# A change to a kernel

A Trainium2 kernel in raw Bass. Each change is traced through the code before it is run; then its result is given, and at the end why.

## The inputs

From the reference program:

~~~python
D_MODEL = 2048
BATCH = 1
SEQ = 256
DEPTH = 2
N_MEM = 256
EPS = 1e-6
SC_WIDTH = 1024
SC_KERNEL = 3
SSD_HEADS = 32
SSD_HEAD_DIM = 64
SSD_WIDTH = SSD_HEADS * SSD_HEAD_DIM
SSD_STATE = 128
SSD_GROUPS = 4
SSD_CONV = 4
SSD_CHUNK = 128
SSD_CONV_DIM = SSD_WIDTH + 2 * SSD_GROUPS * SSD_STATE
DT_MIN = 0.001
DT_MAX = 0.1
MLA_HEADS = 16
MLA_Q_RANK = 768
MLA_KV_RANK = 512
MLA_NOPE = 128
MLA_ROPE = 64
MLA_V = 128
MLA_WIDTH = MLA_HEADS * MLA_V
ROPE_THETA = 10000.0
Q_BLOCK = 128
MEM_HEADS = 4
MEM_HEAD_DIM = 128
MEM_WIDTH = MEM_HEADS * MEM_HEAD_DIM
EVEN_SPLITS = (SC_WIDTH, SC_WIDTH, SC_WIDTH, SC_WIDTH,
               SSD_WIDTH, SSD_CONV_DIM, SSD_HEADS, MEM_WIDTH, MEM_WIDTH)
EVEN_IN = sum(EVEN_SPLITS)
EVEN_OUT = SC_WIDTH + SSD_WIDTH + MEM_WIDTH
ODD_SPLITS = (MLA_Q_RANK, MLA_KV_RANK, MLA_ROPE, MLA_WIDTH, MEM_WIDTH, MEM_WIDTH)
ODD_IN = sum(ODD_SPLITS)
ODD_OUT = MLA_WIDTH + MEM_WIDTH
DEPTH_2 = 1
CHUNK = 64
N_MIXERS = 4
D_FF = 4 * D_MODEL
LRU_C = 8.0
def setup_inputs(seed=0):
    out = dict(first_inputs(seed))
    for name, value in second_inputs(seed + 1).items():
        if name != "x":
            out[name + "_2"] = value
    return out
def setup_inputs(seed=0):
    import zlib
    import numpy as np
    out = dict(_drawn_inputs(seed))
    spreads = {}
    factors = {'mem_norm_w': 8.0,
     'ssd_conv_b': 4.463,
     'norm1_w': 4.374,
     'mla_q_norm_w': 8.0,
     'mla_kv_norm_w': 6.811,
     'norm2_2': 3.304,
     'final_norm_2': 2.883,
     'ret_gn_gain_2': 5.112}
    for name, (base, spread) in spreads.items():
        noise = np.random.default_rng([zlib.crc32(name.encode()), seed]).standard_normal(out[name].shape)
        drawn = base * np.exp(spread * noise) if base else spread * noise
        out[name] = __import__('jax').numpy.asarray(drawn.astype(out[name].dtype))
    for name, factor in factors.items():
        out[name] = (out[name] * factor).astype(out[name].dtype)
    return out
~~~

## The kernel

This version passes the check below. Parts that the changes do not touch are left out, as marked.

~~~python
from contextlib import ExitStack
import numpy as np
import concourse.bass as bass
from concourse import mybir
P = 128
T = 256
D = 2048
EPS = 1e-6
AHEAD = 2
HALF = 8
F32 = mybir.dt.float32
F32R = mybir.dt.float32r
# ... lines 13 to 21 left out
LOG_EXP, EXP_TANH = "natural_log_exp_and_others", "exp_and_others"
# ... lines 23 to 51 left out
CONST = {}
# ... lines 53 to 56 left out
NCONST = _at
class Count:
# ... lines 59 to 62 left out
    def slot(self, j, n):
        assert self.per % n == 0
        return (self.first + j) % n
    def half(self, j, h, lead=0):
        return self.i * (2 * self.per) + (2 * (self.first + j) + h + 1 + lead)
# ... lines 68 to 70 left out
def build(nc, streams, w_dt, vecs, consts, mla_mask, ret_tab, ret_decay, pos, x, mem, out):
    ctx = ExitStack()
    with ctx:
        def sb(name, shape, dt=F32):
            return ctx.enter_context(nc.sbuf_tensor(name, shape, dt))
        def sem(name):
            return ctx.enter_context(nc.semaphore(name))
        NB = 2
        raw = sb("raw", [P, 4, 16, 128])
        w_hi = sb("w_hi", [P, 4, 8, 128], F32R)
        w_lo = sb("w_lo", [P, 4, 8, 128], F32R)
        hs = sb("hs", [P, 16, 2, T], F32R)
        ys = sb("ys", [P, 20, 2, T], F32R)
        lat = sb("lat", [P, 10, 2, T], F32R)
        xT = sb("xT", [P, 16, T])
        kv = sb("kv", [P, 2048])
        half = sb("half", [P, NB, T])
# ... lines 88 to 90 left out
        con = sb("con", [P, NCONST])
        GEN = 4610
        gen = sb("gen", [P, GEN])
        pj = ctx.enter_context(nc.psum_tensor("pj", [P, 2, 512], F32))
        mx = ctx.enter_context(nc.psum_tensor("mx", [P, 6, 512], F32))
        kv_spill = nc.dram_tensor("kv_spill", [2, P, 2048], F32).ap()
        x_spill = nc.dram_tensor("x_spill", [P, 16 * T], F32).ap()
        ident, ones, upto, after = (con[:, CONST[n][0]:CONST[n][1]] for n in ("ident", "ones", "upto", "after"))
        keys = kv[:, 0:1024].rearrange("p (n t) -> p n t", n=4)
        values = kv[:, 1024:2048].rearrange("p (m c) -> p m c", m=2)
        xflat = xT[:].rearrange("p a b -> p (a b)")
        def V(name, k=0):
            a = VEC[name][0] + k
            return vec[:, a:a + 1]
        def carve(start, sizes):
            views, at = [], start
            for n in sizes:
                if at < GEN and at + n > GEN:
                    at = GEN
                views.append(gen[:, at:at + n] if at + n <= GEN else xflat[:, at - GEN:at - GEN + n])
# ... lines 111 to 113 left out
        outs_per = {"mem": 6, "ret_a": 10, "ret_b": 10, "gate_out": 8, "out0": 4, "out1": 4, "ret_out_a": 4, "ret_out_b": 4, "mla": 10}
        first_panel, first_out = {}, {}
        p0 = o0 = 0
        for name in ORDER:
            first_panel[name], first_out[name] = p0, o0
            sizes, n = PHASES[name]
            p0 += len(sizes) * n
            o0 += outs_per.get(name, len(sizes)) * n
        def panels(name, i=0):
            return Count(first_panel[name], len(PHASES[name][0]) if PHASES[name][1] > 1 else 0, i)
        def outputs(name, i=0):
            return Count(first_out[name], outs_per.get(name, len(PHASES[name][0])) if PHASES[name][1] > 1 else 0, i)
# ... lines 126 to 131 left out
        def part(name, i, j, h):
            c, n = panels(name, i), size_ahead(name, j)
# ... lines 134 to 136 left out
            return c, j + AHEAD, 2 * c.slot(j + AHEAD, 2) + h, k if h else 0, max(n, k + 1) if h else min(n, k)
        def by_rows(name, j):
            return name in ("mem", "ret_a", "ret_b") and 4 <= j < 8
        def weights(name, j, c, p, s, h, a, b):
            if by_rows(name, j):
                return [raw[:, c.slot(p, 4)].rearrange("p (t k) c -> p t (k c)", t=4)[:, :, 256 * h:256 * h + 256]] + [
                    w[:, s].rearrange("p (t k) c -> p t (k c)", t=4) for w in (w_hi, w_lo)]
            return raw[:, c.slot(p, 4), a:b, :], w_hi[:, s, 0:b - a, :], w_lo[:, s, 0:b - a, :]
        def cut(j, n):
            return n // 2 if j >= 2 and n <= HALF else HALF
        loaded = [sem(f"weights_loaded{s}") for s in range(4)]
        hi_ready = sem("weights_hi_ready")
        split_ready = sem("weights_split_ready")
        half_started = sem("half_started")
# ... lines 151 to 158 stand in the diff
            mix_ready ydiag_ready xs_ready xs_rows xdt_ready state_ready state_copied yoff_ready
            eq_lhs eq_logits eq_ready z_tanh mz_tanh ssd_gated ssd_squares ssd_summed ssd_y y_ssd_hi y_ssd mem_scores
            mem_shift mem_probs mem_scaled_probs mem_pt mem_pt_copied mem_pv y_mem pos_loaded
            angle_ready sin_ready mask_loaded latent_ready latent_squares lat_ready krope_ready
            rope_turned qk_ready mla_vt mla_vrow mla_scores mla_shift mla_probs mla_probs_scaled
            mla_pt mla_pt_copied mla_pv mla_tanh y_mla ret_tab_loaded decay_loaded decay_used ret_qk
            ret_scores ret_pv ret_o ret_vcent ret_squares ret_summed ret_tanh y_ret y_up
            fin_scale fin_rows fin_act fin_dve out_done""".split()
        S = {n: sem(n) for n in names}
        block = ctx.enter_context(nc.Block())
        total_panels = p0
        def run(engine, name, body, first=0):
# ... lines 171 to 179 left out
        NORM = {"ssd": 0, "b_latent": 4, "kv": 5, "q": 6, "b_final": 7, "b_ret": 8, "ret_a": 9, "ret_b": 13, "b_mlp": 17,
                "b_out": 18}
        RES = ["gate_out", "out0", "out1", "ret_out_a", "ret_out_b"] + [f"down{b}" for b in range(FF_BLOCKS)]
        RES = {n: 16 * k for k, n in enumerate(RES)}
        LAST = f"down{FF_BLOCKS - 1}"
        NEXT = {"out0": ([None], "norm1"), "out1": ([None, "final"], "final_norm1_2"), "ret_out_b": ([None], "norm2_2"),
                LAST: ([None], None)}
# ... lines 187 to 192 stand in the diff
        nv, ny, nt, rstd_sq = carve(1794, [256, 256, 256, 256])
        ny2, nt2, nv2 = carve(1024, [516, 516, 516])
        rstd_final, = carve(4352, [258])
        rstd = wdt[:].rearrange("p a b -> p (a b)")[:, 0:258]
        ss, var4, rs4, tmp4 = small[:, 0:4], small[:, 4:8], small[:, 8:12], small[:, 12:16]
        mstat = small[:, 16:24]
        pstat = small[:, 24:48]
# ... lines 200 to 204 left out
        wd = lat[:].rearrange("p a b c -> p (a b c)")[:, 0:2048].rearrange("p (k c) -> p k c", k=16)
# ... lines 206 to 211 left out
        state, eqx, mo_s, xdte = r0, r1, bT, gen[:, 1032:1544]
# ... lines 213 to 232 left out
        sg_r = gen[:, 1024:2048].rearrange("p (a t) -> p a t", a=4)
        sq_r = gen[:, 0:1024].rearrange("p (a t) -> p a t", a=4)
        v_sum, v_mean = small[:, 208:210], small[:, 216:218]
        up_t = carve(0, [256, 256, 256, 256])
        def fin_bank(g):
            return mx[:, g] if g < 6 else pj[:, g - 6]
        @block.sync
        def _(sp):
            def load(name, i, j, reused=True):
                c = panels(name, i)
                sizes = PHASES[name][0]
                a, b = 128 * sum(sizes[:j]), 128 * sum(sizes[:j + 1])
                if reused:
                    sp.wait_ge(split_ready, c.half(j - 4, 1))
                if by_rows(name, j):
                    columns = streams[name][i, :, 8192:16384].rearrange("p (t k) -> p t k", t=4)
                    sp.dma_start(raw[:, c.slot(j, 4)].rearrange("p (t k) c -> p t (k c)", t=4),
                                 columns[:, :, 512 * (j - 4):512 * (j - 4) + 512]).then_inc(loaded[c.slot(j, 4)], 16)
# ... lines 251 to 261 stand in the diff
                    load_rest = 0
                run(sp, name, lambda i: [load(name, i, j) for j in range(count)], load_rest)
            for r in range(2):
                sp.wait_ge(S["fin_act"], 2 * r + 2)
                sp.wait_ge(S["fin_dve"], 2 * r + 2)
                sp.dma_start(out[0, 128 * r:128 * r + 128], rows[:, r]).then_inc(S["out_done"], 16)
            sp.wait_ge(S["out_done"], 32)
        @block.gpsimd
        def _(pool):
# ... lines 271 to 276 stand in the diff
            run(pool, "mem", spill)
            pool.wait_ge(S["x_tile"], 16)
            pool.dma_start(x_spill, xflat).then_inc(S["x_spilled"], 16)
            pool.wait_ge(S["x_spilled"], 16)
            pool.wait_ge(S["ssd_gated"], 8)
            pool.dma_start(xflat[:, 0:2048], x_spill[:, 0:2048]).then_inc(S["x_loaded"], 16)
            pool.wait_ge(S["x_loaded"], 16)
# ... lines 284 to 286 left out
            pool.dma_start(kv[:], kv_spill[0]).then_inc(S["kv_loaded"], 16)
# ... lines 288 to 295 left out
            def mla_body(i):
                pool.wait_ge(evacuated, outputs("mla", i)(2, 1 + NB))
# ... lines 298 to 311 left out
            pool.wait_ge(S["kv_loaded"], 16)
        @block.scalar
        def _(act):
            A = nc.scalar.activation
            def split(name, i, j, h):
                it = part(name, i, j, h)
                if it:
                    c, p, s, a, b = it
                    act.wait_ge(loaded[c.slot(p, 4)], c.filled(p))
                    if h == 0 or (name in ("out0", "out1") and j % 2 == 0) or (by_rows(name, j) and j < 7):
                        act.wait_ge(half_started, c.half(p - 2, h, 1))
                    w, hi, lo = weights(name, j + AHEAD, c, p, s, h, a, b)
                    A(hi, w, ACT.Copy).then_inc(hi_ready, 1)
            def copy_half(name, i, o, weight=1):
                c = outputs(name, i)
                act.wait_ge(output_ready, c(o, 1))
                A(half[:, c.slot(o, NB)], pj[:, c.slot(o, NB), 0:T], ACT.Copy).then_inc(half_copied, weight)
            def rows_out(name, i, r, dst, scale=1.0, sums=None):
                O = outputs(name, i)
                act.wait_ge(output_ready, O(4 + r, 1))
                A(dst, pj[:, O.slot(4 + r, NB)], ACT.Copy, scale=scale, accum_out=sums).then_inc(half_copied, 1)
                act.drain().then_inc(evacuated, 1)
            def rsqrt(k, v, y, weight=1):
                nc.scalar.preload_act_table_set(LOG_EXP)
                act.wait_ge(S["var_ready"], k)
# ... lines 337 to 351 stand in the diff
                A(rs4[:, 2 * k:2 * k + 2], rs4[:, 2 * k:2 * k + 2], ACT.Exp, scale=-0.5).then_inc(S[rsqrt_], 1)
# ... lines 353 to 371 stand in the diff
                    if j < 4:
# ... lines 373 to 390 stand in the diff
                mem_body(i)
            def gate_body(i):
                for j in range(4):
                    if j == 1:
                        act.wait_ge(evacuated, outputs("gate", i)(0, 1 + NB))
                        A(th_g, z_g, ACT.Tanh, scale=0.5).then_inc(S["gate_tanh"], 1)
                    split("gate", i, j, 0)
# ... lines 398 to 401 left out
            A(dtl[0:64], mx[0:64, 1], ACT.Copy).then_inc(S["dt_copied"], 1)
# ... lines 403 to 417 left out
            def residual(name, ppo):
                gains, column_gain = NEXT.get(name, ([], None))
                def body(i):
                    for j in range(len(PHASES[name][0])):
# ... lines 422 to 426 left out
                        if j % ppo == ppo - 1:
                            if gains:
                                act.wait_ge(S["x_tile"], i * 4 + (RES[name] + o + 1))
                            for k, gain in enumerate(gains):
                                ins = A(sq[k][o % 2], xT[:, i * 4 + o], ACT.Square, scale=dyn(gain, i, o))
                                if k == len(gains) - 1:
                                    ins.then_inc(S["x_square"], 1)
                            if column_gain:
                                A(hs[:, i * 4 + o, 0], xT[:, i * 4 + o], ACT.Copy,
# ... lines 436 to 439 left out
            def mem_exp(c, heads, scores, probs, vh, values_):
                for u in range(heads):
                    A(vh[u].rearrange("p (m c) -> p m c", m=2), values_(u), ACT.Copy)
# ... lines 443 to 447 left out
            def ssd_body(i):
                O = outputs("ssd", i)
                M = Count(0, 1, i)
                for j in range(12):
                    if 2 <= j <= 7:
                        w = VEC["ssd_conv"][0] + 5 * (j - 2)
                        act.wait_ge(evacuated, O(j - 1, 1 + NB))
# ... lines 455 to 462 left out
                    if j == 5:
                        act.wait_ge(S["mem_pt"], M(0, 1))
                        A(pt_s, mx[:, 4], ACT.Copy).then_inc(S["mem_pt_copied"], 1)
                    if j == 5:
                        act.wait_ge(S["cb_ready"], i * 1 + 1)
                        A(brow, mx[:, 0, 256:384], ACT.Copy).then_inc(S["brow_ready"], 1)
# ... lines 469 to 471 left out
                    if j >= 8:
                        act.wait_ge(evacuated, O(j - 1, 1 + NB))
                        A(sz[:, j - 8], cp[j % 2][:, 3:259], ACT.Tanh, scale=0.5).then_inc(S["z_tanh"], 1)
                    if j == 10:
                        act.wait_ge(S["state_ready"], i * 1 + 1)
                        A(state, mx[:, 5], ACT.Copy).then_inc(S["state_copied"], 1)
# ... lines 478 to 489 left out
                    if j == 11:
                        nc.scalar.preload_act_table_set(EXP_TANH)
                        act.wait_ge(evacuated, O(11, 1 + NB))
                        A(th0, cv0, ACT.Tanh, scale=0.5).then_inc(S["mz_tanh"], 1)
                    split("ssd", i, j, 1)
                for n in range(4):
                    act.wait_ge(S["ssd_y"], i * 4 + n + 1)
                    A(ys[:, i * 4 + 4 + n, 0], xs[:, n], ACT.Copy).then_inc(S["y_ssd_hi"], 1)
# ... lines 498 to 523 left out
            def memq_body(i):
                O = outputs("memq", i)
# ... lines 526 to 535 left out
                act.wait_ge(evacuated, O(3, 1 + NB))
                A(mt_m, mz_m, ACT.Tanh, scale=0.5).then_inc(S["mz_tanh"], 1)
                for u in range(2):
                    act.wait_ge(S["mem_pt"], M(u, 1))
                    A(pt_m[:, 512 * u:512 * u + 512], mx[:, 2 + u], ACT.Copy).then_inc(S["mem_pt_copied"], 1)
                split("memq", i, 3, 1)
            act.wait_ge(S["kv_loaded"], 16)
            run(act, "memq", memq_body)
            def mla_body(i):
                O = outputs("mla", i)
                for j in range(8):
# ... lines 547 to 555 left out
                    if j == 7:
                        act.wait_ge(S["mla_vt"], i * 1 + 1)
                        A(vrow_, mx[:, 2], ACT.Copy).then_inc(S["mla_vrow"], 1)
                        act.wait_ge(S["mla_pt"], i * 1 + 1)
                        A(pt_.rearrange("p (u c) -> p u c", u=2), mx[:, 3:5, 0:384],
                          ACT.Copy).then_inc(S["mla_pt_copied"], 1)
# ... lines 562 to 572 left out
                act.wait_ge(evacuated, O(8, 2 + NB))
# ... lines 574 to 576 left out
            def ret_body(name, first):
                def body(i, opening=False):
                    O = outputs(name, i)
                    for j in range(12):
                        if j == 9:
                            act.wait_ge(S["ret_pv"], i * 1 + (first + 1))
                            o_psum = mx[:, 3:5].rearrange("p b c -> p (b c)")
                            A(gen[:, 0:1024], o_psum, ACT.Square).then_inc(S["ret_squares"], 1)
                            A(kv[:, 0:1024], o_psum, ACT.Copy).then_inc(S["ret_o"], 1)
                        if j >= 9:
                            n = j - 9
                            act.wait_ge(evacuated, O(j - 3, 1 + NB))
# ... lines 589 to 601 left out
                    act.wait_ge(evacuated, O(9, 1 + NB))
# ... lines 603 to 623 left out
            for g in range(1, 8, 2):
                act.wait_ge(S["fin_rows"], g + 1)
                A(rows[:, g // 4, 512 * (g % 4):512 * (g % 4) + 512], fin_bank(g), ACT.Copy,
                  scale=rstd[:, 256 + g // 4:257 + g // 4]).then_inc(S["fin_act"], 1)
        @block.vector
        def _(dve):
            v = nc.vector
            TT, TS, STT = v.tensor_tensor, v.tensor_scalar, v.scalar_tensor_tensor
            def split(name, i, j, h):
                it = part(name, i, j, h)
                if it:
                    c, p, s, a, b = it
                    dve.wait_ge(hi_ready, c.half(p, h))
                    w, hi, lo = weights(name, j + AHEAD, c, p, s, h, a, b)
                    TT(lo, w, hi.bitcast(F32), ALU.subtract).then_inc(split_ready, 1)
            def evac(name, i, o, dst, weight=1, scale=None, via=None):
                c = outputs(name, i)
                dve.wait_ge(half_copied, c(o, 1))
                k = c.slot(o, NB)
                if scale is None:
                    TT(dst, pj[:, k, T:2 * T], half[:, k], ALU.add).then_inc(evacuated, weight)
                else:
                    via = dst if via is None else via
                    TT(via, pj[:, k, T:2 * T], half[:, k], ALU.add)
                    dve.drain()
                    TT(dst, via, scale, ALU.mult).then_inc(evacuated, weight)
            def hi_lo(dst, src):
                dve.drain()
                v.tensor_copy(dst[0], src)
                dve.drain()
                return TT(dst[1], src, dst[0].bitcast(F32), ALU.subtract)
            def newton(vv, y, t, out_, s=1.0):
# ... lines 656 to 659 left out
                TS(t, t, -0.5, 1.5, ALU.mult, ALU.add)
# ... lines 661 to 664 left out
            def variance(k, bank, n, vv, a=0, b=T):
                dve.wait_ge(S["stat_ready"], k)
                TS(vv, mx[:, bank, a:b], 1.0 / n, EPS, ALU.mult, ALU.add).then_inc(S["var_ready"], 1)
            def inverse_rms(k, bank, n, vv, y, t, out_, a=0, b=T):
                variance(k, bank, n, vv, a, b)
                dve.wait_ge(S["rsqrt_ready"], k)
                newton(vv, y, t, out_)
            v.nop().then_inc(evacuated, NB)
            def row_variance(k, squares, var):
                dve.wait_ge(S[squares], 1)
                TS(var4[:, 2 * k:2 * k + 2], ss[:, 2 * k:2 * k + 2], 1.0 / D, EPS, ALU.mult,
                   ALU.add).then_inc(S[var], 1)
# ... lines 677 to 724 stand in the diff
            v.memset(wd[:, :, 64:128].bitcast(F32), 0.0)
            dve.wait_ge(S["dt_split"], 1)
            TT(wd[:, :, 32:64], wdt[:], wd[:, :, 0:32].bitcast(F32), ALU.subtract).then_inc(S["dt_split"], 1)
            a, b, c = (vec[:, VEC[n][0]:VEC[n][1]] for n in ("final", "norm1_2", "final_norm1_2"))
            TT(c, a, b, ALU.mult)
            a_v = VEC["ssd_conv"][0]
            TS(vec[:, a_v:a_v + 30 * GROUPS], vec[:, a_v:a_v + 30 * GROUPS], 0.5, None, ALU.mult)
            def gate_body(i):
# ... lines 733 to 741 left out
                dve.wait_ge(S["gate_tanh"], i * 1 + 1)
                STT(out=s_g, in0=th_g, scalar=1.0, in1=z_g, op0=ALU.add, op1=ALU.mult)
# ... lines 744 to 749 left out
                TS(a_g, u_g[:, 0:256], tap(0), None, ALU.mult)
                dve.drain()
                STT(out=e_g, in0=u_g[:, 1:257], scalar=tap(1), in1=a_g, op0=ALU.mult, op1=ALU.add)
                dve.drain()
                STT(out=a_g, in0=u_g[:, 2:258], scalar=tap(2), in1=e_g, op0=ALU.mult, op1=ALU.add)
# ... lines 755 to 758 left out
                STT(out=e_g, in0=a_g, scalar=0.5, in1=b_g, op0=ALU.mult, op1=ALU.mult)
                dve.drain()
                TT(a_g, e_g, s_g, ALU.mult)
                hi_lo((ys[:, i, 0], ys[:, i, 1]), a_g).then_inc(S["y_gate"], 1)
            run(dve, "gate", gate_body)
            zt, mn, ex, den, s1, zz, pp, tt = dtw
            def dt_in():
                dve.wait_ge(S["dt_logits"], 1)
                b0 = VEC["dt_bias"][0]
                TT(zt, mx[:, 0, 0:64].rearrange("p (c h) -> p c h", c=2),
                   vec[:, b0:b0 + 32].unsqueeze(1).to_broadcast([P, 2, 32]), ALU.add)
                dve.drain()
                TS(tt, zt, -1.0, None, ALU.mult)
                dve.drain()
                TT(mn, zt, tt, ALU.min).then_inc(S["dt_exp_in"], 1)
            def dt_out():
                dve.wait_ge(S["dt_exp"], 1)
                TS(den, ex, 2.0, None, ALU.add)
# ... lines 777 to 783 left out
                TS(pp, zz, 1.0 / 15, None, ALU.mult)
                dve.drain()
                for k in (13, 11, 9, 7, 5, 3):
                    STT(out=pp, in0=pp, scalar=1.0 / k, in1=zz, op0=ALU.add, op1=ALU.mult)
# ... lines 788 to 795 left out
            def residual(name, ppo, opp=1, x_all=None):
# ... lines 797 to 801 left out
                def body(i):
                    def column(gain, o):
                        return vec[:, bass.ds(i * 4 + (VEC[gain][0] + o), 1)]
                    for j in range(len(PHASES[name][0])):
# ... lines 806 to 818 left out
                        if j % ppo == ppo - 1 and gains:
# ... lines 820 to 822 left out
                            if column_gain:
                                dve.wait_ge(S["h_hi"], i * 4 + (SQ[name] + o + 1))
                                STT(out=hs[:, i * 4 + o, 1], in0=xT[:, i * 4 + o], scalar=column(column_gain, o),
                                    in1=hs[:, i * 4 + o, 0].bitcast(F32), op0=ALU.mult,
                                    op1=ALU.subtract).then_inc(S["h_ready"], 1)
# ... lines 828 to 877 left out
            def ssd_body(i):
# ... lines 879 to 882 left out
                def conv(n):
                    src, t3, t2 = cp[n % 2], cv[n % 2], th[n % 2]
# ... lines 885 to 901 left out
                def seg_rhs(r):
                    if r >= 2:
                        dve.wait_ge(S["seg_ready"], i * 4 + r - 1)
                    TT(rr[r % 2].rearrange("p (h q) -> p h q", h=4),
                       da[:, r // 2, bass.ds(i * 8 + 4 * (r % 2), 4)].unsqueeze(2).to_broadcast([P, 4, 128]),
                       upto.unsqueeze(1).to_broadcast([P, 4, 128]), ALU.mult).then_inc(S["seg_rhs"], 1)
# ... lines 908 to 916 left out
                for j in range(12):
# ... lines 918 to 927 left out
                    if j == 5:
                        dve.wait_ge(S["seg_ready"], i * 4 + 3)
                        TT(r0.rearrange("p (h d) -> p h d", h=8),
                           da[:, 1, bass.ds(i * 8, 8)].unsqueeze(2).to_broadcast([P, 8, 64]),
                           ones[:, 0:64].unsqueeze(1).to_broadcast([P, 8, 64]), ALU.mult).then_inc(S["eq_lhs"], 1)
                    if j == 5:
                        dve.wait_ge(S["brow_ready"], i * 1 + 1)
                        TT(cbm.rearrange("p (c q) -> p c q", c=2), mx[:, 0, 0:256].rearrange("p (c q) -> p c q", c=2),
                           upto.unsqueeze(1).to_broadcast([P, 2, 128]), ALU.mult).then_inc(S["cb_taken"], 1)
# ... lines 937 to 994 left out
                hi_lo((ys[:, i, 0], ys[:, i, 1]), cv1).then_inc(S["y_mem"], 1)
# ... lines 996 to 1000 left out
                for n in range(4):
                    dve.wait_ge(S["y_ssd_hi"], i * 4 + n + 1)
                    TT(ys[:, i * 4 + 4 + n, 1], xs[:, n], ys[:, i * 4 + 4 + n, 0].bitcast(F32),
                       ALU.subtract).then_inc(S["y_ssd"], 1)
# ... lines 1005 to 1034 left out
            TS(ang, ang, pi, -pi, ALU.min, ALU.max).then_inc(S["angle_ready"], 1)
# ... lines 1036 to 1060 left out
            hi_lo((lat[:, 0:4, 0], lat[:, 0:4, 1]), lraw[:, 0:4]).then_inc(S["lat_ready"], 1)
# ... lines 1062 to 1093 left out
            def mla_body(i):
                for j in range(8):
                    if j == 5:
# ... lines 1097 to 1103 left out
                        TS(pstat[:, 0:4], pstat[:, 0:4], -MLA_SCALE, None, ALU.mult).then_inc(S["mla_shift"], 1)
# ... lines 1105 to 1164 left out
            def ret_body(name, first):
                def body(i, opening=False):
# ... lines 1167 to 1193 left out
                    for j in range(12):
# ... lines 1195 to 1203 left out
                        if j == 8:
                            dve.wait_ge(half_copied, outputs(name, i)(5, 1))
# ... lines 1206 to 1279 left out
        def _(pe):
            mm = nc.tensor.matmul
            def panel(name, i, j, pieces, before={}, mid={}, late=()):
                c, O = panels(name, i), outputs(name, i)
                s = 2 * c.slot(j, 2)
# ... lines 1285 to 1287 left out
                pe.wait_ge(split_ready, c.half(j, 0))
                for o, moving, at, opens, closes, weight in pieces:
                    k = O.slot(o, NB)
                    if opens:
                        pe.wait_ge(evacuated, O(o, 1))
                    order = [t for t in range(len(moving)) if t not in late] + list(late)
                    for t in order:
# ... lines 1295 to 1297 left out
                        if h and u == 0:
                            pe.wait_ge(split_ready, c.half(j, 1))
# ... lines 1300 to 1303 left out
                        ins = mm(pj[:, k], w_hi[:, s + h, u], m, start=opens and t == 0, stop=False)
                        if u == 0 and not (h and late):
                            ins.then_inc(half_started, 1 if h else started)
                        ins = mm(pj[:, k, 0:T], w_lo[:, s + h, u], m[:, 0], start=False,
                                 stop=closes and t == order[-1])
                    if late:
                        ins.then_inc(half_started, 1)
                    if closes:
                        ins.then_inc(output_ready, weight)
            def tiles(src, a, b):
                return [src[:, k] for k in range(a, b)]
            def whole(name, i, j, src, before={}, mid={}, o=None):
                panel(name, i, j, [(j if o is None else o, tiles(src, 0, 16), 0, True, True, 1)], before, mid)
            def row_panel(name, i, j, src):
                c, O = panels(name, i), outputs(name, i)
                s = 2 * c.slot(j, 2)
# ... lines 1320 to 1324 left out
                pe.wait_ge(split_ready, c.half(j, 0))
                for n, (r, u) in enumerate(order):
                    h, k = u // 2, 4 * (j - 4) + u
                    if n == 2 + 2 * (not opens):
                        pe.wait_ge(split_ready, c.half(j, 1))
                    if opens and u == 0:
                        pe.wait_ge(evacuated, O(4 + r, 1))
                    bank = pj[:, O.slot(4 + r, NB)]
                    x_hi, x_lo = (src[:, k, q, 128 * r:128 * r + 128] for q in range(2))
                    hi, lo = (w[:, s + h].rearrange("p (t k) c -> p t k c", t=4)[:, :, u % 2] for w in (w_hi, w_lo))
                    ins = mm(bank, x_hi, hi, start=opens and u == 0, stop=False)
                    if n in (0, 6 if opens else 4):
                        ins.then_inc(half_started, 1)
                    mm(bank, x_hi, lo, start=False, stop=False)
                    ins = mm(bank, x_lo, hi, start=False, stop=closes and u == 3)
                    if closes and u == 3:
                        ins.then_inc(output_ready, 1)
            def transpose_to(dst, src):
                return nc.tensor.transpose(dst, src, ident)
# ... lines 1344 to 1381 stand in the diff
                ins = mm(mx[:, 1], wd[:, k], hs[:, k], start=k == 0, stop=k == 15)
            ins.then_inc(S["dt_raw"], 1)
            def dt_rows():
                pe.wait_ge(S["dt_copied"], 1)
                for r in range(2):
                    a = 128 * r
                    mm(mx[:, 0, 32 * r:32 * r + 32], dtl[0:64, a:a + 128], ident[0:64, 0:32], start=True, stop=False)
                    mm(mx[:, 0, 32 * r:32 * r + 32], dtl[0:64, a:a + 128], ident[0:64, 32:64], start=False,
                       stop=False)
                    ins = mm(mx[:, 0, 32 * r:32 * r + 32], dtl[0:64, T + a:T + a + 128], ident[0:64, 0:32],
                             start=False, stop=True)
                ins.then_inc(S["dt_logits"], 1)
            def gate_out_body(i):
                for j in range(4):
                    pieces = [(2 * j + u, tiles(ys, 0, 8), 8 * u, True, True, 1) for u in range(2)]
# ... lines 1397 to 1401 left out
            mm(mx[:, 1, 0:32], after, da[:, 0], start=True, stop=True).then_inc(S["dte_logits"], 1)
            def residual(name, ppo, src, before, done=0, late=()):
                def body(i, begin=0, last_tiles=()):
                    for j in range(begin, len(PHASES[name][0])):
                        n = PHASES[name][0][j]
                        a = (j % ppo) * n
                        panel(name, i, j, [(j // ppo, tiles(src, a, a + n), 0, j % ppo == 0, j % ppo == ppo - 1, 1)],
                              {t - a: w for t, w in before.items() if a <= t < a + n},
                              late=last_tiles if j == 0 else ())
                if done or late:
                    body(0, done, late)
                run(pe, name, body, int(bool(done or late)))
            def two_panels(name, src, cut_, wait):
                c, O = panels(name, 0), outputs(name, 0)
                def some(j, a, b):
                    s, k = 2 * c.slot(j, 2), O.slot(j, NB)
                    for t in range(a, b):
                        h, u = t // HALF, t % HALF
                        if u == 0:
                            pe.wait_ge(split_ready, c.half(j, h))
                        ins = mm(pj[:, k], w_hi[:, s + h, u], src[:, t], start=t == 0, stop=False)
                        if j == 0 and u == 0:
                            ins.then_inc(half_started, 1)
                        if j == 1 and t == cut_:
                            ins.then_inc(half_started, 2)
                        ins = mm(pj[:, k, 0:T], w_lo[:, s + h, u], src[:, t, 0], start=False, stop=t == 15)
                    if b == 16:
                        ins.then_inc(output_ready, 1)
                for j in range(2):
                    pe.wait_ge(evacuated, O(j, 1))
# ... lines 1432 to 1435 left out
            def square_sum(ready, n=1, rows=False, columns=True):
                pe.wait_ge(S["acc_ready"], ready)
                for k in range(n):
                    if rows:
                        for r in range(2):
                            ins = mm(mx[:, k, T + r:T + r + 1], acc[k][:, 128 * r:128 * r + 128], ones[:, 0:1],
                                     start=True, stop=True)
                    if columns:
# ... lines 1444 to 1460 left out
            def ssd_body(i):
                O = outputs("ssd", i)
                M = Count(0, 1, i)
                def seg(r):
# ... lines 1465 to 1467 left out
                    mm(mx[:, 1 + r % 2], after, rr[r % 2], start=True, stop=True).then_inc(S["seg_ready"], 1)
# ... lines 1469 to 1476 left out
                def scores():
                    pe.wait_ge(evacuated, O(0, 1 + NB))
# ... lines 1479 to 1485 left out
                def stat():
                    pe.wait_ge(S["ssd_summed"], i * 1 + 1)
                    mm(mx[:, 5, 0:T], ones, ssq[:, 0], start=True, stop=True).then_inc(S["stat_ready"], 1)
                for j in range(12):
# ... lines 1490 to 1520 left out
                    if j == 9:
# ... lines 1522 to 1524 left out
                        mm(mx[:, 5], brow, xdte, start=True, stop=True).then_inc(S["state_ready"], 1)
# ... lines 1526 to 1544 left out
            def memq_body(i):
                O = outputs("memq", i)
                M = Count(4, 2, i)
                for j in range(4):
                    whole("memq", i, j, hs)
                    if j == 2:
                        pe.wait_ge(evacuated, O(1, 1 + NB))
# ... lines 1552 to 1559 left out
            pe.wait_ge(S["kv_loaded"], 16)
            run(pe, "memq", memq_body)
            def mla_body(i):
                O = outputs("mla", i)
                kv_t, q_t = tiles(lat, 0, 4), tiles(lat, 4, 10)
                for j in range(8):
# ... lines 1566 to 1578 left out
                    if j in (5, 6):
                        u = j - 5
                        pe.wait_ge(evacuated, O(5 + u, 1 + NB))
# ... lines 1582 to 1605 left out
            def ret_body(name, first):
                def body(i, opening=False):
                    def stat():
                        pe.wait_ge(S["ret_summed"], i * 1 + (first + 1))
                        mm(mx[:, 5, 0:T], ones, sq_r[:, 0], start=True, stop=True).then_inc(S["stat_ready"], 1)
# ... lines 1611 to 1659 left out
            pe.wait_ge(evacuated, Count(first_out[LAST])(16, NB))
# ... lines 1661 to 1707 left out
        elif name in ("ret_a", "ret_b"):
# ... lines 1709 to 1712 left out
        elif name in ("ret_out_a", "ret_out_b"):
# ... lines 1714 to 1733 left out
    for name, src in (("mem_norm", "mem_norm_w"), ("norm0", "norm0_w"), ("norm1", "norm1_w"), ("final", "final_norm_w"),
                      ("norm1_2", "norm1_2"), ("norm2_2", "norm2_2"), ("final_2", "final_norm_2"),
                      ("final_norm1_2", "final_norm_w"),
                      ("q_norm", "mla_q_norm_w"), ("kv_norm", "mla_kv_norm_w"), ("gn_gain", "ret_gn_gain_2"),
                      ("ssd_norm", "ssd_norm_w")):
# ... lines 1739 to 1751 left out
def _constants():
    k, q = np.arange(P)[:, None], np.arange(P)[None, :]
    con = np.zeros((P, NCONST), np.float32)
# ... lines 1755 to 1770 left out
def kernel(**inputs):
# ... lines 1772 to 1774 left out
    con, mask, tab, decay = _constants()
# ... lines 1776 to 1789 left out
~~~

## The check

Each version is built for the chip and then run in the instruction-level simulator with its race detector on. The run must end, and the outputs must be finite and agree with the reference within bounds. A version can fail by a data race, a semaphore race, a deadlock, NaN or inf, wrong values, a read of memory that it has not written, or a refusal by the build. The simulator fills memory that was never written with NaN and refuses most reads of bytes that still belong to an earlier tile.

## Change 1, to the kernel above

~~~diff
--- before.py
+++ after.py
@@ -151,8 +151,9 @@
         output_ready = sem("output_ready")
         half_copied = sem("half_copied")
         evacuated = sem("evacuated")
-        names = """mem_rows x_rows tables mem_squares mem_var mem_rsqrt mem_scaled x_squares x_var x_rsqrt x_scaled
-            transposed part_hi part_taken kv_spilled kv_free kv_loaded gate_tanh
+        names = """mem_rows0 mem_rows1 mem_rows2 mem_rows3 x_rows tables mem_squares mem_var mem_rsqrt mem_diag mem_row
+            x_squares x_var x_rsqrt x_diag x_row transposed part_hi part_taken x_turned x_copied x_normed x_hi h0_ready
+            keys_ready kv_spilled kv_free kv_loaded gate_tanh
             y_gate dt_split dt_raw dt_copied dt_logits dt_exp_in dt_exp dt_ready dte_logits dte_ready x_tile x_square
             x_spilled x_loaded acc_ready stat_ready var_ready rsqrt_ready h_hi h_ready conv_begun
             conv_done conv_tanh bc_ready cb_ready cb_taken brow_ready seg_rhs seg_ready decay_ready
@@ -187,6 +188,12 @@
         SQ = {n: 16 * k for k, n in enumerate(NEXT)}
         rows = gen[:, 0:4096].rearrange("p (r c) -> p r c", r=2)
         mem_rows = xflat.rearrange("p (r c) -> p r c", r=2)
+        diag = gen[:, 4096:4352]
+        x_norm = gen[:, 0:4096].rearrange("p (a t) -> p a t", a=16)
+        H0, at_ = {}, 0
+        for i_, j_, n_ in [(0, 6, 3), (0, 7, 3)] + [(1, k, 1) for k in range(4)] + [(1, k, 2) for k in range(4, 7)]:
+            H0[i_, j_] = range(at_, at_ + n_)
+            at_ += n_
         z_g, c_g, v_g, b_g, th_g, u_g, a_g, e_g, s_g = carve(0, [256] * 5 + [260] + [256] * 3)
         res = carve(0, [256, 256])
         sq, acc = [carve(512, [256, 256]), carve(1536, [256, 256])], carve(1024, [256, 256])
@@ -251,11 +258,21 @@
                     return
                 sp.dma_start(raw[:, c.slot(j, 4), 0:sizes[j], :].rearrange("p t c -> p (t c)"),
                              streams[name][i, :, a:b]).then_inc(loaded[c.slot(j, 4)], 16)
-            sp.dma_start(mem_rows, mem.rearrange("b (r p) c -> p (b r) c", p=P)).then_inc(S["mem_rows"], 16)
+            def mem_columns(c):
+                sp.dma_start(mem_rows[:, :, 512 * c:512 * c + 512],
+                             mem.rearrange("b (r p) c -> p (b r) c", p=P)[:, :, 512 * c:512 * c + 512]
+                             ).then_inc(S[f"mem_rows{c}"], 16)
             for name in ORDER:
                 count = len(PHASES[name][0])
                 if name == "mem":
-                    for j in range(count):
+                    mem_columns(0)
+                    load(name, 0, 0, False)
+                    for c in range(1, 4):
+                        mem_columns(c)
+                    load(name, 0, 1, False)
+                    load(name, 0, 2, False)
+                    sp.dma_start(rows, x.rearrange("b (r p) c -> p (b r) c", p=P)).then_inc(S["x_rows"], 16)
+                    for j in range(3, count):
                         load(name, 0, j, j >= 4)
                     load_rest = 1
                 else:
@@ -271,6 +288,7 @@
             pool.nop().then_inc(S["kv_free"], 1)
             def spill(i):
                 pool.wait_ge(evacuated, outputs("mem", i)(5, 1 + NB))
+                pool.wait_ge(S["keys_ready"], i * 1 + 1)
                 pool.dma_start(kv_spill[i], kv[:]).then_inc(S["kv_spilled"], 16)
                 pool.wait_ge(S["kv_spilled"], i * 16 + 16)
                 pool.nop().then_inc(S["kv_free"], 1)
@@ -337,15 +355,14 @@
                 A(y, v, ACT.Ln)
                 act.drain()
                 A(y, y, ACT.Exp, scale=-0.5).then_inc(S["rsqrt_ready"], weight)
+            act.dma_start(con[:], consts).then_inc(S["tables"], 16)
             act.dma_start(vec[:], vecs).then_inc(S["tables"], 16)
-            act.dma_start(con[:], consts).then_inc(S["tables"], 16)
             act.dma_start(wdt[:], w_dt).then_inc(S["tables"], 16)
-            act.dma_start(rows, x.rearrange("b (r p) c -> p (b r) c", p=P)).then_inc(S["x_rows"], 16)
+            nc.scalar.preload_act_table_set(LOG_EXP)
             def row_square(k, src, r):
-                junk = hs[:, 8 * k + 4 * r:8 * k + 4 * r + 4].rearrange("p a b c -> p (a b c)")
+                junk = lat[:, 4 * r:4 * r + 4].rearrange("p a b c -> p (a b c)")
                 A(junk, src[:, r], ACT.Square, accum_out=ss[:, 2 * k + r:2 * k + r + 1])
             def row_rsqrt(k, var, rsqrt_):
-                nc.scalar.preload_act_table_set(LOG_EXP)
                 act.wait_ge(S[var], 1)
                 A(rs4[:, 2 * k:2 * k + 2], var4[:, 2 * k:2 * k + 2], ACT.Ln)
                 act.drain()
@@ -353,19 +370,18 @@
             def hi_columns(g, dst, w):
                 act.wait_ge(S["transposed"], g + 1)
                 for u in range(2):
-                    c = 2 * (g % 8) + u
+                    c = 2 * g + u
                     A(dst[:, c, 0], mx[:, g % 6, T * u:T * (u + 1)], ACT.Copy, scale=V(w, c)).then_inc(S["part_hi"], 1)
-            act.wait_ge(S["mem_rows"], 16)
-            for r in range(2):
-                row_square(0, mem_rows, r)
-            act.drain().then_inc(S["mem_squares"], 1)
-            row_rsqrt(0, "mem_var", "mem_rsqrt")
-            for s in range(4):
-                act.wait_ge(loaded[s // 2], 16)
+            def first_split(s):
+                if s % 2 == 0:
+                    act.wait_ge(loaded[s // 2], 16)
                 A(w_hi[:, s], raw[:, s // 2, HALF * (s % 2):HALF * (s % 2) + HALF], ACT.Copy).then_inc(hi_ready, 1)
             act.wait_ge(S["tables"], 48)
             for g in range(8):
                 hi_columns(g, ys, "mem_norm")
+                if g in (1, 7):
+                    first_split(g // 4 * 2)
+                    first_split(g // 4 * 2 + 1)
             def mem_body(i):
                 for j in range(8):
                     split("mem", i, j, 0)
@@ -373,18 +389,24 @@
                         copy_half("mem", i, j)
                     if j == 7:
                         for r in range(2):
-                            rows_out("mem", i, r, values[:, r])
+                            rows_out("mem", i, r, values[:, r], rs4[:, r:r + 1])
                     split("mem", i, j, 1)
                     if i == 0 and j < 2:
+                        row_square(0, mem_rows, j)
+                        if j == 1:
+                            act.drain().then_inc(S["mem_squares"], 1)
+                    if i == 0 and j == 2:
+                        row_rsqrt(0, "mem_var", "mem_rsqrt")
+                    if i == 0 and j in (2, 3):
                         act.wait_ge(S["x_rows"], 16)
-                        row_square(1, rows, j)
-                        if j == 1:
+                        row_square(1, rows, j - 2)
+                        if j == 3:
                             act.drain().then_inc(S["x_squares"], 1)
-                    if i == 0 and j == 2:
+                    if i == 0 and j == 4:
                         row_rsqrt(1, "x_var", "x_rsqrt")
-                    if i == 1 and j < 4:
-                        hi_columns(16 + 2 * j, hs, "norm0")
-                        hi_columns(17 + 2 * j, hs, "norm0")
+                    for c in H0.get((i, j), ()):
+                        act.wait_ge(S["x_normed"], c + 1)
+                        A(hs[:, c, 0], x_norm[:, c], ACT.Copy).then_inc(S["x_hi"], 1)
                     if i == 1 and j == 4:
                         A(wd[:, :, 0:32], wdt[:], ACT.Copy).then_inc(S["dt_split"], 1)
             for i in range(2):
@@ -677,48 +699,67 @@
             def row_inverse(k, rsqrt):
                 dve.wait_ge(S[rsqrt], 1)
                 newton(*(w[:, 2 * k:2 * k + 2] for w in (var4, rs4, tmp4, rs4)))
-            def row_scale(k, src, r):
-                return TS(src[:, r], src[:, r], rs4[:, 2 * k + r:2 * k + r + 1], None, ALU.mult)
+            def row_diag(k, ready):
+                for r in range(2):
+                    ins = TS(diag[:, 128 * r:128 * r + 128], ident, rs4[:, 2 * k + r:2 * k + r + 1], None, ALU.mult)
+                ins.then_inc(S[ready], 1)
             def lo_columns(g, dst, w):
                 for u in range(2):
-                    c = 2 * (g % 8) + u
-                    dve.wait_ge(S["part_hi"], 16 * (g >= 16) + 2 * (g % 8) + 2)
+                    c = 2 * g + u
+                    dve.wait_ge(S["part_hi"], 2 * g + 2)
                     STT(out=dst[:, c, 1], in0=mx[:, g % 6, T * u:T * u + T], scalar=V(w, c),
                         in1=dst[:, c, 0].bitcast(F32), op0=ALU.mult, op1=ALU.subtract).then_inc(S["part_taken"], 1)
-            row_variance(0, "mem_squares", "mem_var")
-            row_inverse(0, "mem_rsqrt")
-            for r in range(2):
-                ins = row_scale(0, mem_rows, r)
-            ins.then_inc(S["mem_scaled"], 1)
-            for s in range(4):
+            def first_split(s):
                 dve.wait_ge(hi_ready, s + 1)
                 TT(w_lo[:, s], raw[:, s // 2, HALF * (s % 2):HALF * (s % 2) + HALF], w_hi[:, s].bitcast(F32),
                    ALU.subtract).then_inc(split_ready, 1)
+            dve.wait_ge(S["tables"], 48)
             for g in range(8):
                 lo_columns(g, ys, "mem_norm")
+                if g in (1, 7):
+                    first_split(g // 4 * 2)
+                    first_split(g // 4 * 2 + 1)
+            def h0_lo(cs):
+                for c in cs:
+                    dve.wait_ge(S["x_hi"], c + 1)
+                    TT(hs[:, c, 1], x_norm[:, c], hs[:, c, 0].bitcast(F32), ALU.subtract).then_inc(S["h0_ready"], 1)
             def mem_body(i):
                 for j in range(8):
                     if j == 0:
                         dve.wait_ge(S["kv_free"], i * 1 + 1)
+                    if i == 0 and j == 2:
+                        row_variance(0, "mem_squares", "mem_var")
+                    if i == 0 and j == 3:
+                        row_inverse(0, "mem_rsqrt")
+                        row_diag(0, "mem_diag")
+                    if i == 0 and j == 4:
+                        row_variance(1, "x_squares", "x_var")
+                    if i == 0 and j == 5:
+                        row_inverse(1, "x_rsqrt")
+                        dve.wait_ge(S["mem_row"], 1)
+                        row_diag(1, "x_diag")
                     split("mem", i, j, 0)
                     if j < 4:
                         evac("mem", i, j, keys[:, j])
+                    if j == 4:
+                        dve.wait_ge(S["mem_row"], 1)
+                        TT(keys, keys, mx[:, 4, 0:256].unsqueeze(1).to_broadcast([P, 4, T]),
+                           ALU.mult).then_inc(S["keys_ready"], 1)
                     split("mem", i, j, 1)
-                    for g in (8 + 8 * i + 2 * j, 9 + 8 * i + 2 * j) if j < 4 else ():
-                        if i == 0:
-                            dve.wait_ge(S["transposed"], g + 1)
-                            v.tensor_copy(xT[:, 2 * g - 16:2 * g - 14].rearrange("p a t -> p (a t)"),
-                                          mx[:, g % 6]).then_inc(S["part_taken"], 2)
-                        else:
-                            lo_columns(g, hs, "norm0")
-                    if i == 0 and j == 2:
-                        row_variance(1, "x_squares", "x_var")
-                    if i == 0 and j == 3:
-                        row_inverse(1, "x_rsqrt")
-                    if i == 0 and j in (4, 5):
-                        ins = row_scale(1, rows, j - 4)
-                        if j == 5:
-                            ins.then_inc(S["x_scaled"], 1)
+                    if i == 0 and 1 <= j <= 4:
+                        for g in (2 * j - 2, 2 * j - 1):
+                            dve.wait_ge(S["x_turned"], g + 1)
+                            v.tensor_copy(xT[:, 2 * g:2 * g + 2].rearrange("p a t -> p (a t)"),
+                                          mx[:, g % 4]).then_inc(S["x_copied"], 1)
+                    done = [k for k in H0 if k < (i, j)]
+                    if done and (i, j) <= (1, 7):
+                        h0_lo(H0[done[-1]])
+                    if (i, j) in H0:
+                        if (i, j) == (0, 6):
+                            dve.wait_ge(S["x_row"], 1)
+                        for c in H0[i, j]:
+                            STT(out=x_norm[:, c], in0=xT[:, c], scalar=V("norm0", c), in1=mx[:, 5, 0:256],
+                                op0=ALU.mult, op1=ALU.mult).then_inc(S["x_normed"], 1)
             for i in range(2):
                 mem_body(i)
             v.memset(u_g[:, 0:2], 0.0)
@@ -1344,38 +1385,70 @@
             def columns(g):
                 if g >= 6:
                     pe.wait_ge(S["part_taken"], 2 * (g - 6) + 2)
-                src = mem_rows if g < 8 else rows
+                if g % 2 == 0:
+                    pe.wait_ge(S[f"mem_rows{g // 2}"], 16)
                 for u in range(2):
                     for r in range(2):
-                        c = 2 * (g % 8) + u
+                        c = 2 * g + u
                         ins = transpose_to(mx[:, g % 6, T * u + 128 * r:T * u + 128 * r + 128],
-                                           src[:, r, 128 * c:128 * c + 128])
+                                           mem_rows[:, r, 128 * c:128 * c + 128])
                 ins.then_inc(S["transposed"], 1)
-            pe.wait_ge(S["tables"], 48)
-            pe.wait_ge(S["mem_scaled"], 1)
-            for g in range(8):
-                columns(g)
+            def x_columns(g):
+                if g >= 4:
+                    pe.wait_ge(S["x_copied"], g - 3)
+                for u in range(2):
+                    for r in range(2):
+                        c = 2 * g + u
+                        ins = transpose_to(mx[:, g % 4, T * u + 128 * r:T * u + 128 * r + 128],
+                                           rows[:, r, 128 * c:128 * c + 128])
+                ins.then_inc(S["x_turned"], 1)
+            def spread(ready, bank, done):
+                pe.wait_ge(S[ready], 1)
+                mm(mx[:, bank, 0:T], ones, diag, start=True, stop=True).then_inc(S[done], 1)
+            def first_panel():
+                c, O = panels("mem", 0), outputs("mem", 0)
+                s, k = 2 * c.slot(0, 2), O.slot(0, NB)
+                for g in range(4):
+                    columns(g)
+                pe.wait_ge(evacuated, O(0, 1))
+                for q in range(4):
+                    if q % 2 == 0:
+                        pe.wait_ge(split_ready, c.half(0, q // 2))
+                    pe.wait_ge(S["part_taken"], 4 * q + 4)
+                    for t in range(4 * q, 4 * q + 4):
+                        h, u = t // 8, t % 8
+                        ins = mm(pj[:, k], w_hi[:, s + h, u], ys[:, t], start=t == 0, stop=False)
+                        if u == 0:
+                            ins.then_inc(half_started, 1)
+                        ins = mm(pj[:, k, 0:T], w_lo[:, s + h, u], ys[:, t, 0], start=False, stop=t == 15)
+                    if q < 2:
+                        columns(2 * q + 4)
+                        columns(2 * q + 5)
+                ins.then_inc(output_ready, 1)
             def mem_body(i):
                 for j in range(8):
-                    if j < 4:
+                    if i == 0 and j == 0:
+                        first_panel()
+                    elif j < 4:
                         whole("mem", i, j, ys)
                     else:
                         row_panel("mem", i, j, ys)
-                    if j == 0:
-                        if i == 0:
+                    if i == 0 and 1 <= j <= 4:
+                        if j == 1:
                             pe.wait_ge(S["x_rows"], 16)
-                        else:
-                            pe.wait_ge(S["x_scaled"], 1)
-                    if j < 4:
-                        columns(8 + 8 * i + 2 * j)
-                        columns(9 + 8 * i + 2 * j)
-            pe.wait_ge(S["part_taken"], 16)
+                        x_columns(2 * j - 2)
+                        x_columns(2 * j - 1)
+                    if i == 0 and j == 3:
+                        spread("mem_diag", 4, "mem_row")
+                    if i == 0 and j == 5:
+                        spread("x_diag", 5, "x_row")
+            pe.wait_ge(S["tables"], 48)
             for i in range(2):
                 mem_body(i)
             def gate_body(i):
                 for j in range(4):
                     whole("gate", i, j, hs)
-            pe.wait_ge(S["part_taken"], 48)
+            pe.wait_ge(S["h0_ready"], 16)
             run(pe, "gate", gate_body)
             pe.wait_ge(S["dt_split"], 2)
             for k in range(16):
~~~

### Trace

Step 1. The diff, hunk by hunk.
- Names: `mem_rows` becomes four semaphores; `*_scaled` go; `*_diag`, `*_row`, `x_turned`, `x_copied`, `x_normed`, `x_hi`, `h0_ready`, `keys_ready` come.
- Views: `diag` = gen 4096:4352, `x_norm` = gen 0:4096 (over `rows`), table `H0`.
- sync: mem in four column DMAs, loads interleaved, x moved to this queue.
- gpsimd: spill also waits `keys_ready`.
- scalar: table order, junk in `lat`, later squares, `first_split`, scaled `rows_out`, new hi copies of h0.
- vector: diagonals, key scaling, xT copies, `x_norm`, lo parts.
- tensor: `first_panel`, `x_columns` (mx 0-3), `spread` (mx 4, 5), new waits.

Step 2. Counts in `H0`: 3 + 3 + 4 + 6 = 16, c = 0..15. (0,6) gives 0-2, (0,7) 3-5, (1,0)..(1,3) 6-9, (1,4) 10-11, (1,5) 12-13, (1,6) 14-15. `h0_lo(H0[done[-1]])` runs at (0,7) for (0,6), and last at (1,7) for (1,6), each once. `h0_ready` reaches 16, as `pe.wait_ge(S["h0_ready"], 16)` asks.

Step 3. `first_panel`. `columns(0..3)` fill banks 0-3 after `mem_rows0` and `mem_rows1`; g=0,1 use c 0..3, columns 0:512, matching DMA 0. q=0 waits `split_ready` 1 and `part_taken` 4. Vector does lo 0, lo 1, then splits 0 and 1, behind scalar's same order. q=0 then transposes g=4,5 (banks 4, 5, fresh); q=1 waits 8, then g=6,7 wait `part_taken` 2 and 4. q=2 waits `split_ready` 2 and 12; q=3 waits 16. No cycle. `half_started` rises at t=0 and t=8, which is the 2 that scalar's split(0,0) wants. The last `ins` is the t=15 lo matmul, carrying `output_ready`. The function name shadows the dict only inside the tensor body; `panels` still sees the outer one.

Step 4. Can xT copies overwrite mem_rows that is still read? They share `xflat`. Copies at (0,1), g=0,1, write xflat 0:1024, in row block 0. Its transposes are finished (`part_taken` 16 precedes `x_turned`). Scalar squares block 0 at the end of (0,0); vector at (0,1) first does `evac`, waiting on the `half_copied` from scalar's (0,1), behind the square in a strict FIFO. Block 1 (2048 up) is written at (0,3), after `row_variance(0...)` waited `mem_squares` at (0,2). Ordered.

Step 5. PSUM. `x_columns(0)` reuses bank 0 after g=6, whose lo read is within `part_taken` 16 and whose hi read preceded it. g=4..7 wait `x_copied` 1..4, the copy of g-4. Bank 4 gets `mem_row`, bank 5 `x_row`, both after all mem readers. Each has one matmul with start, so has_written is cleared first. Bank 5's last reader, the STT at (1,6), precedes `x_normed` 16, then `x_hi`, then `h0_ready`, before the gate. ACT and DVE do not share a bank at once: lo waits `2 * g + 2`, both hi halves.

Step 6. Value of `spread`: ones.T @ diag at column 128r+n gives rs of row n in block r on every partition. Keys have tokens on the free dim, so the multiply fits; values have tokens on partitions and take `rs4[:, r:r+1]`. h0 = xT * norm0 * rs. Each vector op has a single PSUM input. The arithmetic agrees.

Step 7. Key scaling reads `keys[:, 3]` just evacuated on the same engine with no printed drain. The Trainium skill says the per-op DRAIN does not make such a read safe, so a real chain is needed. At j=4 `split(...,4,0)` waits `hi_ready` for panel 6. Scalar issued that after `half_started` for half(4,0,1), which is row panel 4's n=6. The panel's row r=1 opening waits `evacuated` O(5,1), meaning output 3 is done. `order` is not printed; but the `n == 2` wait for half 1 when opening implies u=2 at n=2, so r=1 opens at n=4, before 6. The chain holds in both i, and completes before the TT.
For i=1, `kv_free` 2 follows the spill, which follows `keys_ready` 1.

Step 8. `newton` to `row_diag`: the tail (lines 661-664) is left out; whether it drains is not visible. The removed lines had the same adjacency, `row_inverse(0)` then a TS reading rs4, and that version is clean under the same detector, so the unseen tail is not altered by this change.
diag rewritten at (0,5): `dve.wait_ge(S["mem_row"], 1)` first.

Step 9. `x_norm` over `rows`: last readers are transposes g=7 (`x_turned` 8, awaited at (0,4)) and squares (`x_squares`). First write at (0,6) comes after both. Its xT input: all copies precede `x_diag` on vector, and `x_row` is awaited, so they have landed. lo waits `x_hi`, which waits `x_normed`. `u_g` memset touches gen 1280:1282, x_norm column 5, whose hi and lo reads come before.

Step 10. rs4 at scalar (0,7): scalar waited `x_normed` at (0,6), after vector's newton and `mem_row`. Junk in `lat`: reuse of block 0 at (0,2) comes after the drain at (0,1); `wd` memset comes after `x_squares`.

Step 11. Deadlock walk. Vector (0,2) waits `mem_squares` from scalar (0,1). Scalar (0,2) end waits `mem_var`, given at vector's (0,2) start. Tensor j=3 waits `mem_diag`, from vector's (0,3) start, needing `mem_rsqrt` and `x_turned` 4 (tensor j=2). Scalar (0,4) split 1 wants half_started 11, panel 5's start, which needs `x_copied` 4, set at vector (0,2). Vector (0,5) wants `x_rsqrt`, after that. Tensor j=5 wants `x_diag`, at vector (0,5)'s start, before split(5,1) needs panel 6. Scalar (0,6) end wants vector's (0,6) end, which needs only earlier scalar splits. All advance.

Step 12. DMA: x on the sync queue has its own semaphore, waited at 16 by tensor and scalar; three tables are waited at the full 48, now by vector too. The removed waits (`*_scaled`, 48 on `part_taken`) have replacements.

Step 13. No fault remains in the printed lines. The riskiest access is the same-engine read of keys at j=4, closed by `pe.wait_ge(evacuated, O(4 + r, 1))` through `half_started` and `hi_ready`; the next is xT over mem_rows, closed by `half_copied` and `mem_squares`. The forecast is a pass, with residual risk in unseen lines.

Verdict before the run: it passes the check (chance of passing: 83 in 100).

### Result

The version passed the check. It also gave the right result on a Trainium2 chip.

## Why change 1 passed

A near version failed with a data race:

~~~text
PsumBankConflict: PSUM bank conflict (core 0): DVE READ(mx) and the earlier Activation READ(mx) both use PSUM bank 2, partitions 0-31, and nothing orders them: the earlier instruction is Activation instruction #5 and engine DVE is only synchronized with Activation instructions through #4.
Prior Instruction I-1305 : ACT Activation out=[dt.float32r@ys_set+512:[[10240, 128], [1, 256]]] in=[dt.float32@mx_set+256:[[3072, 128], [1, 256]], 0, dt.float32@vec_set+1:[[412, 128], [1, 1]], 0] func=ActivationFunctionType.Copy  update:S[part_hi]++1
[cut]
~~~

From that version to this one:

~~~diff
--- before.py
+++ after.py
@@ -707,5 +707,5 @@
                 for u in range(2):
                     c = 2 * g + u
-                    dve.wait_ge(S["part_hi"], c + 1)
+                    dve.wait_ge(S["part_hi"], 2 * g + 2)
                     STT(out=dst[:, c, 1], in0=mx[:, g % 6, T * u:T * u + T], scalar=V(w, c),
                         in1=dst[:, c, 0].bitcast(F32), op0=ALU.mult, op1=ALU.subtract).then_inc(S["part_taken"], 1)
~~~

The change rewrites the line that orders two readers of one PSUM bank, although for g below 8 the count it waits for stays the same, `2 * g + 2`. For each g, ACT in `hi_columns` reads both halves of `mx[:, g % 6]`, and DVE in `lo_columns` reads the same two halves. The skill page on PSUM says two engines must not access one bank and quadrant at once, and that reads against reads collide even at disjoint columns.

`dve.wait_ge(S["part_hi"], 2 * g + 2)` keeps them apart: both ACT copies of the bank have completed before DVE's first read of it.

The near version waited for `c + 1`. At g=0, u=0 that is 1, so DVE may start after ACT's first copy. The printed ACT instruction reads `mx_set+256` with `vec_set+1`, which is g=0, u=1: the second half of the same bank. The message says DVE is synchronized only through Activation #4 and the unordered read is #5. The cut message does not print the DVE instruction; it is likely the u=0 `STT`. "Bank 2" is likely the physical number of `mx[:, 0]`, behind the two banks of `pj`. With `2 * g + 2` the wait at g=0 is 2 and covers #5.

This version passed in the simulator and on the chip. The near version's chip behaviour is not run.

The trace in hindsight. Step 5 decided it: "lo waits `2 * g + 2`, both hi halves" is the wait that the near version loses.

Step 11 is false where it says vector's (0,6) end "needs only earlier scalar splits": that place also has `dve.wait_ge(S["x_row"], 1)`, raised by the tensor engine's `spread` after row panel 5. No cycle follows, since `x_diag` is given at vector's (0,5) start.

Step 7 rests on the left-out `order`, inferred from the `n == 2 + 2 * (not opens)` wait. Step 8 rests on the left-out tail of `newton` and leans on the earlier kernel. The pass settles both for the simulator's detector, and the right chip result agrees without proving the ordering. Step 13 ranks the keys read above the shared bank, where the near version actually broke.

To carry over. When a change rewrites a handoff in which ScalarE and VectorE both read one PSUM bank, check that the count waited for covers every access of the other engine to that bank, not just the half whose result is needed.
